# A change to a kernel

A Trainium2 kernel in Tile for eight cores. Each change is traced through the code before it is run; then its result is given, and at the end why.

## The inputs

From the reference program:

~~~python
D_MODEL = 2048
BATCH = 1
SEQ = 512
DEPTH = 1
CHUNK = 128
GM_WIDTH = D_MODEL // 4
GM_HEAD_DIM = 128
GM_HEADS = GM_WIDTH // GM_HEAD_DIM
ATT_WIDTH = D_MODEL // 4
ATT_HEAD_DIM = 64
ATT_HEADS = ATT_WIDTH // ATT_HEAD_DIM
ATT_KV_HEADS = ATT_HEADS // 4
KV_WIDTH = ATT_KV_HEADS * ATT_HEAD_DIM
WINDOW = 128
SSM_WIDTH = D_MODEL // 2
SSM_HEAD_DIM = 64
SSM_HEADS = SSM_WIDTH // SSM_HEAD_DIM
SSM_GROUPS = 2
SSM_STATE = 128
CONV_WIDTH = 4
BC_WIDTH = SSM_GROUPS * SSM_STATE
CONV_CH = SSM_WIDTH + 2 * BC_WIDTH
MIX_WIDTH = GM_WIDTH + ATT_WIDTH + SSM_WIDTH
IN_SIZES = (GM_WIDTH, GM_WIDTH, ATT_WIDTH, KV_WIDTH, KV_WIDTH, SSM_WIDTH, CONV_CH, SSM_HEADS)
IN_WIDTH = 2 * GM_WIDTH + ATT_WIDTH + 2 * KV_WIDTH + SSM_WIDTH + CONV_CH + SSM_HEADS
D_FF = 4 * D_MODEL
NEG_INF = -1e30
EPS = 1e-6
kernel_name = 'hybrid_gmlp_swa_ssd_parallel_heads'
_drawn_inputs = setup_float32
def setup_float32(seed: int = 0) -> dict:
    key = jax.random.key(0)
    ks = jax.random.split(key, 26)
    L, D = DEPTH, D_MODEL
    def nrm(k, shape, scale):
        return jax.random.normal(k, shape, jnp.float32) * scale
    dt0 = jnp.exp(jax.random.uniform(ks[15], (L, SSM_HEADS), jnp.float32, np.log(1e-3), np.log(1e-1)))
    return {
        'x': nrm(ks[0], (BATCH, SEQ, D), 1.0),
        'c': nrm(ks[1], (BATCH, D), 1.0),
        'ada_w': nrm(ks[2], (L, D, 6 * D), 0.5 * D ** -0.5),
        'ada_b': nrm(ks[3], (L, 6 * D), 0.02),
        'norm1_g': 1.0 + nrm(ks[4], (L, D), 0.05),
        'w_in': nrm(ks[5], (L, D, IN_WIDTH), D ** -0.5),
        'gm_ln_g': 1.0 + nrm(ks[6], (L, GM_HEADS, GM_HEAD_DIM), 0.05),
        'gm_ln_b': nrm(ks[7], (L, GM_HEADS, GM_HEAD_DIM), 0.02),
        'gm_ws': nrm(ks[8], (L, GM_HEADS, CHUNK, CHUNK), CHUNK ** -0.5),
        'gm_bs': 1.0 + nrm(ks[9], (L, GM_HEADS, CHUNK), 0.05),
        'gm_norm_g': 1.0 + nrm(ks[10], (L, GM_WIDTH), 0.05),
        'attn_sinks': nrm(ks[11], (L, ATT_HEADS), 0.5),
        'attn_norm_g': 1.0 + nrm(ks[12], (L, ATT_WIDTH), 0.05),
        'conv_w': nrm(ks[13], (L, CONV_WIDTH, CONV_CH), CONV_WIDTH ** -0.5),
        'conv_b': nrm(ks[14], (L, CONV_CH), 0.02),
        'dt_bias': dt0 + jnp.log(-jnp.expm1(-dt0)),
        'a_log': jnp.log(jax.random.uniform(ks[16], (L, SSM_HEADS), jnp.float32, 1.0, 16.0)),
        'd_skip': 1.0 + nrm(ks[17], (L, SSM_HEADS), 0.1),
        'ssm_norm_g': 1.0 + nrm(ks[18], (L, SSM_WIDTH), 0.05),
        'w_out': nrm(ks[19], (L, MIX_WIDTH, D), MIX_WIDTH ** -0.5),
        'norm2_g': 1.0 + nrm(ks[20], (L, D), 0.05),
        'w_mlp1': nrm(ks[21], (L, D, D_FF), D ** -0.5),
        'w_mlp2': nrm(ks[22], (L, D_FF, D), D_FF ** -0.5),
        'final_norm_g': 1.0 + nrm(ks[23], (D,), 0.05),
    }
def setup_float32(seed=0):
    import zlib
    import numpy as np
    out = dict(_drawn_inputs(seed))
    spreads = {}
    factors = {'norm1_g': 3.137,
     'gm_ln_g': 104.527,
     'gm_ln_b': 200.0,
     'gm_bs': 74.667,
     'gm_norm_g': 7.046,
     'attn_sinks': 31.707,
     'attn_norm_g': 8.0,
     'conv_b': 8.0,
     'd_skip': 116.938,
     'ssm_norm_g': 5.164,
     'norm2_g': 5.097}
    for name, (base, spread) in spreads.items():
        noise = np.random.default_rng([zlib.crc32(name.encode()), seed]).standard_normal(out[name].shape)
        drawn = base * np.exp(spread * noise) if base else spread * noise
        out[name] = __import__('jax').numpy.asarray(drawn.astype(out[name].dtype))
    for name, factor in factors.items():
        out[name] = (out[name] * factor).astype(out[name].dtype)
    return out
def setup_inputs():
    return {k: jnp.asarray(v).astype(jnp.bfloat16) for k, v in setup_float32(0).items()}
~~~

## The kernel

This version passes the check below. Parts that the changes do not touch are left out, as marked.

~~~python
from concourse import mybir
import concourse.bass as bass
from concourse.masks import make_identity
BF = mybir.dt.bfloat16
F32 = mybir.dt.float32
ALU = mybir.AluOpType
ACTF = mybir.ActivationFunctionType
AX = mybir.AxisListType
CORES8 = ("core_a", "core_b", "hbm")
D = 2048
T = 512
NCH = 4
PAY2 = 128 + 4
PAY3 = 256 + 2
PAY5 = 128 + 1
OFF_U, OFF_V, OFF_Q, OFF_K, OFF_VA, OFF_Z, OFF_X = 0, 512, 1024, 1536, 1664, 1792, 2816
OFF_B = OFF_X + 1024
OFF_C = OFF_B + 256
OFF_DT = OFF_X + 1536
def input_shard_spec():
    return {
        "c": (None, CORES8),
        "ada_w": (None, CORES8, None),
        "gm_ln_g": (None, ("core_a", "core_b"), "hbm"),
        "gm_ln_b": (None, ("core_a", "core_b"), "hbm"),
        "gm_ws": (None, ("core_a", "core_b"), None, None),
        "gm_bs": (None, ("core_a", "core_b"), None),
        "gm_norm_g": (None, CORES8),
        "attn_norm_g": (None, CORES8),
        "attn_sinks": (None, CORES8),
        "dt_bias": (None, CORES8),
        "a_log": (None, CORES8),
# ... lines 33 to 40 left out
def kernel(tc, ins, outs):
    nc = tc.nc
    V, S, P, PE = nc.vector, nc.scalar, nc.gpsimd, nc.tensor
    G8 = [list(range(8))]
    out_ap = outs[0]
    ins = {k: v[tuple(slice(None) for _ in v.shape)] for k, v in ins.items()}
    spid = nc.sync.partition_id()
    gpid = nc.gpsimd.partition_id()
    vpid = nc.vector.partition_id()
# ... lines 50 to 55 left out
    ):
        _n = [0]
        def pt(shape, dt, name):
            return perm.tile(shape, dt, name=name)
        def acc(dt=F32):
            return psa.tile([128, 512] if dt == F32 else [128, 1024], dt, name="acc", tag="acc")
        def mps(dt=F32):
            return psm.tile([128, 512] if dt == F32 else [128, 1024], dt, name="mps", tag="mps")
        pools = {"cur": tmp, "tmp": tmp}
        WO_TAGS = {"rsm", "xssq", "xrs", "s4", "r4", "rb"}
        SYNC = mybir.DependencyInfo(mybir.DependencyClass.Sync, mybir.DependencyReason.DATA)
        def tt(shape, dt, name, bufs=2):
            pool = tmp if name in WO_TAGS else pools["cur"]
            return pool.tile(shape, dt, name=name, tag=name, bufs=bufs)
        chain = []
        def load(out, in_, after=None):
            d = nc.sync.dma_start(out=out, in_=in_)
            if after is not None:
                tc.add_manual_dep(d.ins, after.ins.name, SYNC, reason="exchange first")
            if len(chain) >= 2:
                tc.add_manual_dep(d.ins, chain[-2].ins.name, SYNC, reason="bounded loads")
            chain.append(d)
            return d
        crow = pt([2, 128], BF, "crow")
        nc.sync.dma_start(out=crow[:], in_=ins["c"][0].rearrange("(r p) -> r p", p=128))
        xr = r0.tile([128, 4, D], BF, name="xr", offset=16384)
        for t in range(4):
            nc.sync.dma_start(out=xr[:, t], in_=ins["x"][0, t * 128:(t + 1) * 128, :])
        adaw = ins["ada_w"][0].rearrange("(k p) n -> p k n", p=128)
        ada1 = r0.tile([128, 2, 4096], BF, name="ada1", offset=0)
        for k in range(2):
            nc.sync.dma_start(out=ada1[:, k], in_=adaw[:, k, 0:4096])
        modr = pt([128, 8, 32], F32, "modr")
        modr2 = pt([128, 8, 64], F32, "modr2")
        e1r = pt([128, 8, T], BF, "e1r")
        e2r = [pt([128, 8, 2 * PAY2], F32, f"e2r{c}") for c in range(2)]
        e3r = [pt([128, 8, PAY3], F32, f"e3r{c}") for c in range(2)]
        w2a = pt([128, 8, 1024], BF, "w2a")
        wo = pt([128, 16, 256], BF, "wo")
        ph1_cm = tc.sbuf_pool(name="ph1", bufs=1)
        ph1 = ph1_cm.__enter__()
        tmp1_cm = tc.sbuf_pool(name="tmp1", bufs=2)
        pools["cur"] = tmp1_cm.__enter__()
        ident = pt([128, 128], BF, "ident")
        make_identity(nc, ident[:])
        RT = ph1.tile([128, 128], BF, name="RT")
        V.memset(RT[:], 0.0)
        P.dma_start(out=RT[0:16], in_=ins["norm1_g"][0].rearrange("(r p) -> r p", p=128))
        P.dma_start(out=RT[16:112], in_=ins["ada_b"][0].rearrange("(r p) -> r p", p=128))
        RT2 = ph1.tile([16, 128], BF, name="RT2")
# ... lines 106 to 111 left out
        def wtile(name):
            return ph1.tile([128, 16, 128], BF, name=name)
        wUQ, wV, wX, wZ, wX1 = [wtile(n) for n in ("wUQ", "wV", "wX", "wZ", "wX1")]
        wdt = ph1.tile([128, 16, 2], BF, name="wdt")
        P.memset(wX1[:, :, 64:128], 0.0)
        vx = (spid // 2) * 128 + (1 - spid % 2) * 64
        half = (spid // 2) % 2
        nc.sync.dma_start(out=wX1[:, :, 0:64], in_=win[:, :, bass.ds(half * 256 + (spid // 4) * 128 + (spid % 2) * 64 + OFF_B, 64)])
        nc.sync.dma_start(out=wX1[:, :, bass.ds((spid % 2) * 32 + 64, 32)], in_=win[:, :, bass.ds(half * 128 + (spid // 4) * 64 + (spid % 2) * 32 + OFF_K, 32)])
        hv = ph1.tile([128, 3, 2], BF, name="hv")
        sinkb = ph1.tile([128, 1], BF, name="sinkb")
        RT3 = ph1.tile([8, 128], BF, name="RT3")
        V.memset(RT3[:], 0.0)
        wsr = ph1.tile([128, 128], BF, name="wsr")
        lbr = ph1.tile([1, 128], BF, name="lbr")
        V.memset(lbr[:], 0.0)
        bsr = ph1.tile([1, 128], BF, name="bsr")
        fgr = pt([128, 256], BF, "fgr")
        nc.sync.dma_start(out=hv[:, 0], in_=ins["dt_bias"].to_broadcast([128, 2]))
        nc.sync.dma_start(out=hv[:, 1], in_=ins["a_log"].to_broadcast([128, 2]))
        cneg = pt([128, 8], F32, "cneg")
        V.memset(cneg[:], -0.5)
# ... lines 134 to 138 left out
        V.memset(onec[:], 1.0)
        onesb = pt([128, 128], BF, "onesb")
        V.memset(onesb[:], 1.0)
        selg = pt([128, 2], BF, "selg")
        V.memset(selg[:], 0.0)
        V.memset(selg[0:64, 0:1], 1.0)
        V.memset(selg[64:128, 1:2], 1.0)
        amask = ph1.tile([128, 260], BF, name="amask")
        V.memset(amask[:], 0.0)
        dmask = ph1.tile([128, 4, 128], BF, name="dmask")
# ... lines 149 to 153 left out
        def rsqrt(out, ssq, n, eps, w):
            m = tt([128, 8], F32, "rsm")
            V.tensor_scalar(out=m[:, 0:w], in0=ssq, scalar1=1.0 / n, scalar2=eps, op0=ALU.mult, op1=ALU.add)
            P.tensor_tensor(out=out, in0=m[:, 0:w], in1=cneg[:, 0:w], op=ALU.pow)
        EN = mybir.EngineType
        man = tc.manual_schedule(engines={EN.PE, EN.DVE, EN.Activation, EN.Pool})
        man.__enter__()
        pc = mps(BF)
        PE.transpose(pc[:, 0:2], crow[:], ident[0:2, 0:2])
        cact = pt([128, 2], BF, "cact")
        cth = pt([128, 2], F32, "cth")
        S.activation(cth[:], pc[:, 0:2], ACTF.Tanh, scale=0.5)
        cT = pt([128, 2], F32, "cT")
        S.activation(cT[:], pc[:, 0:2], ACTF.Copy, scale=0.5)
        V.scalar_tensor_tensor(out=cact[:], in0=cth[:], scalar=1.0, in1=cT[:], op0=ALU.add, op1=ALU.mult)
        hT = ph1.tile([128, 16, T], BF, name="hT")
        modp1 = pt([128, 32], F32, "modp1")
        mk0 = pt([128, 32], F32, "mk0")
        pm1 = [None]
        def x_stats(t):
            ssq = tt([128, 1], F32, "xssq", 4)
            jv = tt([128, 16, 128], BF, "mx")[:].rearrange("p a b -> p (a b)")
            if t == 1:
                V.scalar_tensor_tensor(out=jv, in0=xr[:, t], scalar=1.0, in1=xr[:, t], op0=ALU.mult, op1=ALU.mult, accum_out=ssq[:])
            else:
                S.activation(jv, xr[:, t], ACTF.Square, accum_out=ssq[:])
            return ssq
        def x_rstd(ssq):
            rs = tt([128, 1], F32, "xrs", 4)
            rsqrt(rs[:], ssq[:], D, 1e-6, 1)
            return rs
        def x_scale(t, rs):
            V.tensor_scalar(out=xr[:, t], in0=xr[:, t], scalar1=rs[:], scalar2=None, op0=ALU.mult)
        def x_transpose(t):
            for half in range(2):
                px = mps(BF)
                for i in range(8):
                    k = half * 8 + i
                    PE.transpose(px[:, i * 128:(i + 1) * 128], xr[:, t, k * 128:(k + 1) * 128], ident[:])
                dst = hT[:, half * 8:half * 8 + 8, t * 128:(t + 1) * 128]
                srcv = px[:].rearrange("p (k q) -> p k q", q=128)
                if half == 0:
                    V.tensor_copy(dst, srcv)
                else:
                    S.copy(dst, srcv)
        def ada_first(k):
            if k == 0:
                pm1[0] = acc()
            pm = pm1[0]
            for j in range(32):
                PE.matmul(pm[:, k * 32 + j:k * 32 + j + 1], lhsT=ada1[:, k, j * 128:(j + 1) * 128], rhs=cact[:, k:k + 1], start=True, stop=True)
            if k == 0:
                V.tensor_copy(mk0[:], pm[:, 0:32])
                return None
            return V.tensor_add(modp1[:], mk0[:], pm[:, 32:64])
# ... lines 209 to 226 left out
        RTT = pt([128, 128], F32, "RTT")
# ... lines 228 to 234 left out
        RTH = pt([128, 16], F32, "RTH")
        V.tensor_copy(RTH[:, 4:8], RTT2[:, 4:8])
        V.tensor_scalar(out=RTH[:, 0:4], in0=RTT2[:, 0:4], scalar1=0.5, scalar2=None, op0=ALU.mult)
        V.tensor_scalar(out=RTH[:, 8:9], in0=RTT2[:, 8:9], scalar1=0.5, scalar2=None, op0=ALU.mult)
        pwm = acc()
# ... lines 240 to 243 left out
        def gather(dst, src, sem):
            inc = cc.remote_dma_broadcast_einops(dst[:], src[:], remote_sem=cc.sems[sem], repeat="R p f -> S p R f")
            cc.wait_inc(cc.sems[sem], inc, acquire=[dst[:]])
        gather(modr, modp1, 0)
        dgw = ph1.tile([128, 9, 128], BF, name="dgw")
# ... lines 249 to 268 left out
        for q in range(2):
            ad = r0.tile([128, 2, 4096], BF, name=f"adq{q}", offset=16384 * q)
# ... lines 271 to 274 left out
        xo = ph1.tile([128, 4, 256], BF, name="xo")
# ... lines 276 to 279 left out
        def single(shape, dt, name):
            return ph1.tile(shape, dt, name=name)
        def silu(dst, src, **kw):
            S.activation(dst, src, ACTF.Silu, **kw)
        def ck(c):
            return slice(c * 128, (c + 1) * 128)
# ... lines 286 to 295 left out
        V.tensor_reduce(out=mod1[:], in_=modr[:].rearrange("p r f -> p f r"), axis=AX.X, op=ALU.add)
        V.tensor_add(mod1[:], mod1[:], RTT[:, 16:48])
        G1 = pt([128, 16], F32, "G1")
        V.scalar_tensor_tensor(out=G1[:], in0=mod1[:, 16:32], scalar=1.0, in1=RTT[:, 0:16], op0=ALU.add, op1=ALU.mult)
# ... lines 300 to 305 left out
        def proj_T(w, p=None, ks=range(16)):
            if p is None:
                p = acc()
            for k in ks:
                PE.matmul(p[:], lhsT=w[:, k], rhs=hT[:, k], start=(k == 0), stop=(k == 15))
            return p
        def proj_tok(w, p, cs):
            for c in cs:
                for k in range(16):
                    PE.matmul(p[:, ck(c)], lhsT=hT[:, k, ck(c)], rhs=w[:, k], start=(k == 0), stop=(k == 15))
# ... lines 316 to 323 left out
        def dt_part(cs):
            for c in cs:
                for k in range(16):
                    PE.matmul(pdt[:, 2 * c:2 * c + 2], lhsT=hT[:, k, ck(c)], rhs=wdt[:, k], start=(k == 0), stop=(k == 15))
# ... lines 328 to 337 left out
        V.tensor_tensor(out=dtp[:], in0=pdt[:, 0:8].rearrange("p (c h) -> p c h", h=2), in1=hv[:, 0].unsqueeze(1).to_broadcast([128, 4, 2]), op=ALU.add)
        ax = single([128, 4, 2], F32, "ax")
        V.tensor_scalar(out=ax[:], in0=dtp[:], scalar1=-1.0, scalar2=None, op0=ALU.mult)
        V.tensor_tensor(out=ax[:], in0=ax[:], in1=dtp[:], op=ALU.min)
# ... lines 342 to 348 left out
        V.scalar_tensor_tensor(out=dt[:], in0=dtp[:], scalar=0.0, in1=ax[:], op0=ALU.max, op1=ALU.add)
        da = single([128, 4, 2], F32, "da")
        V.scalar_tensor_tensor(out=da[:], in0=dt[:], scalar=-1.0, in1=arep[:].unsqueeze(1).to_broadcast([128, 4, 2]), op0=ALU.mult, op1=ALU.mult)
# ... lines 352 to 362 left out
        V.tensor_scalar(out=nacs[:], in0=pcs[:, 0:8], scalar1=-1.0, scalar2=None, op0=ALU.mult)
# ... lines 364 to 378 left out
        def decays(b):
            par = pars[b]
            S.activation(cdec[:, 4 * b:4 * b + 4], par[:].rearrange("p (a b) -> p a b", a=4)[:, :, 127], ACTF.Exp)
            for i in range(4):
                g = 4 * b + i
                S.activation(Db[:, g], par[:, i * 128:(i + 1) * 128], ACTF.Exp, bias=nacs[:, g:g + 1])
# ... lines 385 to 390 left out
        V.scalar_tensor_tensor(out=xs[:].rearrange("p c h q -> p (c h q)"), in0=xth[:], scalar=1.0, in1=pxs[:], op0=ALU.add, op1=ALU.mult)
# ... lines 392 to 395 left out
        V.tensor_tensor(out=xdt[:], in0=xsv, in1=dt[:].rearrange("p a b -> p (a b)").unsqueeze(2).to_broadcast([128, 8, 64]), op=ALU.mult)
# ... lines 397 to 415 left out
        L = single([128, 8, 128], BF, "L")
        def make_L(b):
            V.tensor_tensor(out=L[:, 4 * b:4 * b + 4].rearrange("p (c h) l -> p c h l", h=2), in0=pcb[:, b * 256:(b + 1) * 256].rearrange("p (c l) -> p c l", c=2).unsqueeze(2).to_broadcast([128, 2, 2, 128]), in1=Db[:, 4 * b:4 * b + 4].rearrange("p (c h) l -> p c h l", h=2), op=ALU.mult)
        xd2 = single([128, 6, 64], BF, "xd2")
        V.tensor_tensor(out=xd2[:], in0=xdt[:, 0:6], in1=Db[:, 0:6, 127:128].to_broadcast([128, 6, 64]), op=ALU.mult)
# ... lines 421 to 424 left out
        V.tensor_tensor(out=wsT[:], in0=pr[:, 128:256], in1=trif[:], op=ALU.mult)
# ... lines 426 to 452 left out
        py = mps()
# ... lines 454 to 465 left out
        V.tensor_tensor(out=y[:].rearrange("p (c h) q -> p c h q", h=2), in0=xs[:], in1=hv[:, 2].unsqueeze(1).unsqueeze(3).to_broadcast([128, 4, 2, 64]), op=ALU.mult)
        V.tensor_tensor(out=y[:], in0=y[:], in1=py[:].rearrange("p (g q) -> p g q", g=8), op=ALU.add)
        modp2 = pt([128, 64], F32, "modp2")
        def ada_rest(q):
            ad = ads[q]
            pm = mps()
            for j in range(32):
                for k in range(2):
                    PE.matmul(pm[:, j:j + 1], lhsT=ad[:, k, j * 128:(j + 1) * 128], rhs=cact[:, k:k + 1], start=(k == 0), stop=(k == 1))
            S.copy(modp2[:, q * 32:(q + 1) * 32], pm[:, 0:32])
# ... lines 476 to 487 left out
        def gate_stats(h):
            for c in (2 * h, 2 * h + 1):
                st6 = tt([128, 6], F32, "st6")
                V.bn_stats(out=st6[:], in_=v2[:, c])
                V.bn_aggr(out=mv[:, c], in_=st6[:])
            rsqrt(rv4[:, 2 * h:2 * h + 2], mv[:, 2 * h:2 * h + 2, 1], 1.0, 1e-5, 2)
        def attn_out(h):
            po = mps()
            for c in (2 * h, 2 * h + 1):
                for b in range(J0[c] // 128, 2):
                    PE.matmul(po[:, (c % 2) * 128:(c % 2 + 1) * 128], lhsT=bv[:, c - 1 + b, 64:192], rhs=pTs[h][:, (c % 2) * 256 + b * 128:(c % 2) * 256 + (b + 1) * 128], start=(b == J0[c] // 128), stop=(b == 1))
            S.copy(ga[64:128, 2 * h:2 * h + 2], po[64:128, 0:256].rearrange("p (c t) -> p c t", c=2))
        vns = single([128, NCH, 128], BF, "vns")
        def gate_norm(h):
            for c in (2 * h, 2 * h + 1):
                V.tensor_scalar(out=vns[:, c], in0=v2[:, c], scalar1=mv[:, c, 0:1], scalar2=rv4[:, c:c + 1], op0=ALU.subtract, op1=ALU.mult)
        def gate(h):
            cs = slice(2 * h, 2 * h + 2)
            pg = mps()
            for c in (2 * h, 2 * h + 1):
                PE.matmul(pg[:, (c % 2) * 128:(c % 2 + 1) * 128], lhsT=vns[:, c], rhs=wsT[:], start=True, stop=True)
            V.scalar_tensor_tensor(out=gt[0:64, cs], in0=pg[0:64, 0:256].rearrange("p (c t) -> p c t", c=2), scalar=RTT3[0:64, 4:5], in1=gconst[0:64].unsqueeze(1).to_broadcast([64, 2, 128]), op0=ALU.mult, op1=ALU.add)
            V.tensor_tensor(out=ga[0:64, cs], in0=gt[0:64, cs], in1=u2[0:64, h * 256:(h + 1) * 256].rearrange("p (c t) -> p c t", c=2), op=ALU.mult)
        sqs = {}
        def ga_sq(h):
            sq = sqs[h] = tt([128, 2, 128], BF, "sq")
            V.tensor_tensor(out=sq[:], in0=ga[:, 2 * h:2 * h + 2], in1=ga[:, 2 * h:2 * h + 2], op=ALU.mult)
            pv = payp[h][:].rearrange("p (c w) -> p c w", c=2)
            V.tensor_scalar(out=pv[:, :, 64:128].bitcast(BF), in0=ga[:, 2 * h:2 * h + 2], scalar1=RTT3[:, 2:3], scalar2=None, op0=ALU.mult)
        def ga_pay(h):
            pv = payp[h][:].rearrange("p (c w) -> p c w", c=2)
            pst = mps()
            for c in range(2):
                PE.matmul(pst[:, 2 * c:2 * c + 2], lhsT=sqs[h][:, c], rhs=selg[:], start=True, stop=True)
            V.tensor_copy(pv[:, :, 128:130], pst[:, 0:4].rearrange("p (c s) -> p c s", c=2))
        def z_silu(h):
            cs = slice(2 * h, 2 * h + 2)
            silu(zs[:, cs], pZs[h][:, 0:256].rearrange("p (c f) -> p c f", c=2))
        def z_mul(h):
            cs = slice(2 * h, 2 * h + 2)
            V.tensor_tensor(out=yb[:, cs], in0=yv[:, cs], in1=zs[:, cs], op=ALU.mult)
        def z_pay(h):
            pyt = mps(BF)
            for c in range(2):
                PE.transpose(pyt[:, c * 128:(c + 1) * 128], yb[:, 2 * h + c], ident[:])
            pv = payp[h][:].rearrange("p (c w) -> p c w", c=2)
            for c in (2 * h, 2 * h + 1):
                yj = tt([128, 128], BF, "yj")
                S.activation(yj[:], yb[:, c], ACTF.Square, accum_out=yss[:, c:c + 1])
            V.tensor_scalar(out=pv[:, :, 0:64].bitcast(BF), in0=pyt[:, 0:256].rearrange("p (c f) -> p c f", c=2), scalar1=RTT3[:, 3:4], scalar2=None, op0=ALU.mult)
            return V.tensor_tensor(out=pv[:, :, 130:132], in0=gsel[:].unsqueeze(1).to_broadcast([128, 2, 2]), in1=yss[:, 2 * h:2 * h + 2].unsqueeze(2).to_broadcast([128, 2, 2]), op=ALU.mult)
        v2 = single([128, NCH, 128], F32, "v2")
        pZs = [None, None]
        def proj_pair(w, p, c):
            for k in range(16):
                PE.matmul(p[:, (c % 2) * 128:(c % 2 + 1) * 128], lhsT=hT[:, k, ck(c)], rhs=w[:, k], start=(k == 0), stop=(k == 15))
        def v_pair(h):
            pV = acc()
            proj_pair(wV, pV, 2 * h)
            proj_pair(wV, pV, 2 * h + 1)
            S.activation(v2[:, 2 * h:2 * h + 2].rearrange("p a b -> p (a b)"), pV[:, 0:256], ACTF.Gelu_apprx_tanh)
        v_pair(0)
        prw = mps()
        PE.matmul(prw[0:1, 0:128], lhsT=onec[:], rhs=wsT[:], start=True, stop=True)
        rw = single([1, 128], BF, "rw")
        V.tensor_copy(rw[:], prw[0:1, 0:128])
        S.activation(u2[:], uq[0:64], ACTF.Gelu_apprx_tanh)
        v_pair(1)
        warm2 = single([128, 1], F32, "warm2")
# ... lines 557 to 559 left out
        for h in range(2):
            ppt = mps(BF)
            lo = J0[2 * h]
            for c in (2 * h, 2 * h + 1):
                for b in range(J0[c] // 128, 2):
                    PE.transpose(ppt[:, (c % 2) * 256 + b * 128:(c % 2) * 256 + (b + 1) * 128], prob[:, c, b * 128:(b + 1) * 128], ident[:])
            pT = single([128, 512], BF, f"pT{h}")
            V.tensor_copy(pT[:, lo:512], ppt[:, lo:512])
            pTs.append(pT)
        gate_norm(0)
        pyo = mps()
        for c in range(1, NCH):
            for h in range(2):
                PE.matmul(pyo[:, (c - 1) * 128:c * 128], lhsT=sel[0:64, 2 + h, ck(c)], rhs=Sb[:, c - 1, h], start=(h == 0), stop=(h == 1))
        pgc = mps()
        PE.matmul(pgc[:, 0:128], lhsT=lbr[:], rhs=rw[:], start=True, stop=False)
        PE.matmul(pgc[:, 0:128], lhsT=onesb[0:1, :], rhs=bsr[:], start=False, stop=True)
        gconst = single([128, 128], F32, "gconst")
        V.tensor_copy(gconst[:], pgc[:, 0:128])
        yo = single([128, 6, 64], F32, "yo")
        V.tensor_tensor(out=yo[:], in0=pyo[:, 0:384].rearrange("p (g q) -> p g q", g=6), in1=eacs[:].rearrange("p a b -> p (a b)")[:, 2:8].unsqueeze(2).to_broadcast([128, 6, 64]), op=ALU.mult)
        V.tensor_tensor(out=y[:, 2:8], in0=y[:, 2:8], in1=yo[:], op=ALU.add)
        pZs[0] = acc()
        proj_pair(wZ, pZs[0], 0)
        proj_pair(wZ, pZs[0], 1)
# ... lines 585 to 594 left out
        gate_norm(1)
        pZs[1] = acc()
        proj_pair(wZ, pZs[1], 2)
        attn_out(1)
# ... lines 599 to 602 left out
        warm3 = pt([128, 1], F32, "warm3")
        S.activation(warm3[:], epst[:], ACTF.Sqrt)
        z_mul(1)
        ada_rest(1)
# ... lines 607 to 610 left out
        w1h = [r0.tile([128, 8, 1024], BF, name=f"w1{kh}", offset=16384 * kh) for kh in range(2)]
        w1v = ins["w_mlp1"][0].rearrange("(k p) n -> p k n", p=128)
        for n, (kh, q) in enumerate(((0, 0), (0, 1), (1, 0), (1, 1), (0, 2), (1, 2), (0, 3), (1, 3))):
            load(w1h[kh][:, :, 256 * q:256 * (q + 1)], w1v[:, 8 * kh:8 * kh + 8, 256 * q:256 * (q + 1)], after=e2i if n == 2 else None)
        w2v = ins["w_mlp2"][0].rearrange("(k p) n -> p k n", p=128)
        for q in range(2):
            for kh in range(2):
                load(w2a[:, 4 * kh:4 * kh + 4, 512 * q:512 * (q + 1)], w2v[:, 4 * kh:4 * kh + 4, 512 * q:512 * (q + 1)])
        xT = pt([128, 2, T], BF, "xT")
        pxo = mps(BF)
        for i in range(2):
            for t in range(4):
                PE.transpose(pxo[:, i * 512 + t * 128:i * 512 + (t + 1) * 128], xo[:, t, i * 128:(i + 1) * 128], ident[:])
        S.copy(xT[:], pxo[:].rearrange("p (a t) -> p a t", a=2))
        tmp1_cm.__exit__(None, None, None)
        ph1_cm.__exit__(None, None, None)
        ph2_cm = tc.sbuf_pool(name="ph2", bufs=1)
        ph2 = ph2_cm.__enter__()
        tmp2_cm = tc.sbuf_pool(name="tmp2", bufs=2)
        pools["cur"] = tmp2_cm.__enter__()
        w2b = ph2.tile([128, 8, 1024], BF, name="w2b")
# ... lines 632 to 634 left out
        x1 = ph2.tile([128, 2, 2, 256], F32, name="x1")
        x1tok = ph2.tile([128, NCH, 256], BF, name="x1tok")
        def wprep(p):
            ev = e2r[p][:].rearrange("p r (c w) -> p r c w", c=2)
            s8 = tt([128, 2, 4], F32, "s4")
            V.tensor_reduce(out=s8[:], in_=ev[:, :, :, 128:132].rearrange("p r c s -> p c s r"), axis=AX.X, op=ALU.add)
            r8 = tt([128, 2, 4], F32, "r4")
            S.activation(r8[:], s8[:], ACTF.Sqrt, scale=1.0 / 512, bias=epst[:])
            rb = tt([128, 2, 4], BF, "rb")
            with nc.allow_low_precision("bf16 rstd, as the bf16 activations it scales"):
                V.reciprocal(rb[:], r8[:])
            return rb
        def wrows(rb):
            prs = mps()
            for i in range(2):
                for c in range(2):
                    PE.matmul(prs[:, i * 256 + c * 128:i * 256 + (c + 1) * 128], lhsT=rb[:, c, 2 + i:3 + i].to_broadcast([128, 128]), rhs=ident[:], start=True, stop=True)
            rag = tt([128, 2, 2, 64], BF, "rag")
            V.tensor_copy(rag[:], rb[:, :, 0:2].unsqueeze(3).to_broadcast([128, 2, 2, 64]))
            pra = mps()
            for c in range(2):
                PE.matmul(pra[:, c * 128:(c + 1) * 128], lhsT=rag[:, c].rearrange("p a b -> p (a b)"), rhs=ident[:], start=True, stop=True)
            rs = tt([128, 2, 2, 128], BF, "rrs")
            S.copy(rs[:].rearrange("p a b c -> p (a b c)"), prs[:])
            ra = tt([128, 2, 128], BF, "rra")
            S.copy(ra[:].rearrange("p a b -> p (a b)"), pra[:, 0:256])
            return rs, ra
        def wscale(p, rs, ra):
            ev = e2r[p][:].rearrange("p r (c w) -> p r c w", c=2)
            mx = tt([128, 16, 2, 128], BF, "mx", 2)
            bvw = ev[:, :, :, 0:128].bitcast(BF)
            for g in range(2):
                V.tensor_tensor(out=mx[:, 4 * g:4 * g + 4], in0=bvw[:, 4 * g:4 * g + 4, :, 0:128], in1=rs[:, g].unsqueeze(1).to_broadcast([128, 4, 2, 128]), op=ALU.mult)
            for g in range(2):
                V.tensor_tensor(out=mx[:, 8 + 4 * g:12 + 4 * g], in0=bvw[:, 4 * g:4 * g + 4, :, 128:256], in1=ra[:].unsqueeze(1).to_broadcast([128, 4, 2, 128]), op=ALU.mult)
            return mx
        def wmm(p, mx, po, ks):
            for k in ks:
                for i in range(2):
                    PE.matmul(po[i][:, 0:256], lhsT=wo[:, k, i * 128:(i + 1) * 128], rhs=mx[:, k].rearrange("p c t -> p (c t)"), start=(k == 0), stop=(k == 15))
        def wfin_a(p, po):
            pay = ph2.tile([128, PAY3], F32, name=f"pay3{p}")
            payb = pay[:, 0:256].bitcast(BF)
            sq = ph2.tile([128, 2, 256], BF, name=f"sq3{p}")
            for i in range(2):
                V.scalar_tensor_tensor(out=x1[:, p, i], in0=po[i][:, 0:256], scalar=g1o[:, i:i + 1], in1=xT[:, i, p * 256:(p + 1) * 256], op0=ALU.mult, op1=ALU.add)
                S.activation(sq[:, i], x1[:, p, i], ACTF.Square)
                V.tensor_scalar(out=payb[:, i * 256:(i + 1) * 256], in0=x1[:, p, i], scalar1=G2[:, i:i + 1], scalar2=None, op0=ALU.mult)
            return pay, sq
        def wfin_b(p, pay, sq):
            pst = mps()
            for c in range(2):
                for i in range(2):
                    PE.matmul(pst[:, c:c + 1], lhsT=sq[:, i, c * 128:(c + 1) * 128], rhs=onec[:], start=(i == 0), stop=(i == 1))
            V.tensor_copy(pay[:, 256:258], pst[:, 0:2])
            gather(e3r[p], pay, 6 + p)
        def x1_tokens(p):
            x1b = ph2.tile([128, 2, 256], BF, name=f"x1b{p}")
            S.copy(x1b[:], x1[:, p])
            pxt = mps(BF)
            for c in range(2):
                for i in range(2):
                    PE.transpose(pxt[:, c * 256 + i * 128:c * 256 + (i + 1) * 128], x1b[:, i, c * 128:(c + 1) * 128], ident[:])
            V.tensor_copy(x1tok[:, 2 * p:2 * p + 2], pxt[:, 0:512].rearrange("p (c f) -> p c f", c=2))
        pb1 = mps()
        b1h = pt([128, 8], F32, "b1h")
        def b1_part(kh, fs):
            for f in fs:
                for k in range(8):
                    PE.matmul(pb1[:, f:f + 1], lhsT=w1h[kh][:, k, f * 128:(f + 1) * 128], rhs=sh2[:, kh * 8 + k:kh * 8 + k + 1], start=(k == 0), stop=(k == 7))
        po0 = [acc() for _ in range(2)]
        rb0 = wprep(0)
        pwm = acc()
        for i in range(4):
            PE.matmul(pwm[:], lhsT=ident[:], rhs=wo[:, 0:2], start=True, stop=True)
        mx0 = wscale(0, *wrows(rb0))
        wmm(0, mx0, po0, range(16))
        rb1 = wprep(1)
        mod2 = pt([128, 4, 16], F32, "mod2")
        V.tensor_reduce(out=mod2[:].rearrange("p a b -> p (a b)"), in_=modr2[:].rearrange("p r f -> p f r"), axis=AX.X, op=ALU.add)
        V.tensor_add(mod2[:].rearrange("p a b -> p (a b)"), mod2[:].rearrange("p a b -> p (a b)"), RTT[:, 48:112])
        modo = pt([128, 4, 2], F32, "modo")
        V.tensor_copy(modo[:], mod2[:, :, bass.ds(vpid * 2, 2)])
        g1o = modo[:, 0]
        G2 = pt([128, 2], F32, "G2")
        V.scalar_tensor_tensor(out=G2[:], in0=modo[:, 2], scalar=1.0, in1=RTT3[:, 0:2], op0=ALU.add, op1=ALU.mult)
        sh2 = pt([128, 16], BF, "sh2")
        V.tensor_copy(sh2[:], mod2[:, 1])
        row1 = wrows(rb1)
        f0 = wfin_a(0, po0)
        wfin_b(0, *f0)
        mx1 = wscale(1, *row1)
        po1 = [acc() for _ in range(2)]
        wmm(1, mx1, po1, range(16))
        f1 = wfin_a(1, po1)
        b1c = pt([128, 8], F32, "b1c")
        tmp2_cm.__exit__(None, None, None)
        ph3_cm = tc.sbuf_pool(name="ph3", bufs=1)
        ph3 = ph3_cm.__enter__()
        tmp3_cm = tc.sbuf_pool(name="tmp3", bufs=2)
        pools["cur"] = tmp3_cm.__enter__()
        e4r = [ph3.tile([128, 8, 256], BF, name=f"e4r{c}") for c in range(NCH)]
        e5r = [ph3.tile([128, 8, PAY5], F32, name=f"e5r{c}") for c in range(NCH)]
        rsq2 = ph2.tile([128, NCH], F32, name="rsq2")
        def mlp1(p):
            rv = e3r[p][:, :, 0:256].bitcast(BF)
            ss = tt([128, 2], F32, "ss3")
            V.tensor_reduce(out=ss[:], in_=e3r[p][:, :, 256:258].rearrange("p r s -> p s r"), axis=AX.X, op=ALU.add)
            ms = tt([128, 2], F32, "ms3")
            V.tensor_scalar(out=ms[:], in0=ss[:], scalar1=1.0 / D, scalar2=1e-6, op0=ALU.mult, op1=ALU.add)
            V.reciprocal(rsq2[:, 2 * p:2 * p + 2], ms[:])
            sr = tt([128, 2], BF, "sr3")
            S.activation(sr[:], ms[:], ACTF.Sqrt)
            hid = hids[p] = tt([128, 8, 256], BF, "hid")
            rr = tt([128, 256], F32, "rr1")
            for f in range(8):
                ph = acc()
                for k in range(16):
                    PE.matmul(ph[:, 0:256], lhsT=w1h[k // 8][:, k % 8, f * 128:(f + 1) * 128], rhs=rv[:, k // 2, (k % 2) * 256:(k % 2 + 1) * 256], start=(k == 0), stop=(k == 15))
                if f == 0:
                    prr = mps()
                    for c in range(2):
                        PE.matmul(prr[:, c * 128:(c + 1) * 128], lhsT=sr[:, c:c + 1].to_broadcast([128, 128]), rhs=ident[:], start=True, stop=True)
                    S.copy(rr[:], prr[:, 0:256])
                if p == 0:
                    pb1 = mps()
                    for k in range(16):
                        PE.matmul(pb1[:, 0:1], lhsT=w1h[k // 8][:, k % 8, f * 128:(f + 1) * 128], rhs=sh2[:, k:k + 1], start=(k == 0), stop=(k == 15))
                    S.copy(b1c[:, f:f + 1], pb1[:, 0:1])
                rl = tt([128, 256], F32, "rl")
                V.scalar_tensor_tensor(out=rl[:], in0=rr[:], scalar=b1c[:, f:f + 1], in1=ph[:, 0:256], op0=ALU.mult, op1=ALU.add)
                V.scalar_tensor_tensor(out=hid[:, f], in0=rl[:], scalar=0.0, in1=rl[:], op0=ALU.max, op1=ALU.mult)
                yield
        def mlp2(c, hid, between):
            mo = tt([128, 2048], BF, "mo")
            for n in range(4):
                pq = acc()
                w2 = w2a if n < 2 else w2b
                for k in range(8):
                    PE.matmul(pq[:], lhsT=hid[:, k, (c % 2) * 128:(c % 2 + 1) * 128], rhs=w2[:, k, (n % 2) * 512:(n % 2 + 1) * 512], start=(k == 0), stop=(k == 7))
                if c == NCH - 1 and n == 3:
                    V.tensor_copy(mo[:, 1536:1792], pq[:, 0:256])
                    S.copy(mo[:, 1792:2048], pq[:, 256:512])
                elif n % 2 == 0:
                    V.tensor_copy(mo[:, n * 512:(n + 1) * 512], pq[:])
                else:
                    S.copy(mo[:, n * 512:(n + 1) * 512], pq[:])
                for f in between.get(n, ()):
                    f()
            inc = cc2.remote_dma_broadcast_einops(e4r[c][:], mo[:].rearrange("p (s f) -> p s f", s=8), remote_sem=cc2.sems[c], rearrange="R p S f -> S p R f")
            cc2.wait_inc(cc2.sems[c], inc, acquire=[e4r[c][:]])
        def finish(c):
            if c == NCH - 1:
                ps = mps()
                for r in range(8):
                    PE.matmul(ps[:, 0:256], lhsT=ident[:], rhs=e4r[c][:, r], start=(r == 0), stop=(r == 7))
            else:
                ps = tt([128, 4, 256], F32, "psum4", 1)
                V.tensor_tensor(out=ps[:], in0=e4r[c][:, 0:4], in1=e4r[c][:, 4:8], op=ALU.add)
                V.tensor_tensor(out=ps[:, 0:2], in0=ps[:, 0:2], in1=ps[:, 2:4], op=ALU.add)
                V.tensor_tensor(out=ps[:, 0], in0=ps[:, 0], in1=ps[:, 1], op=ALU.add)
                ps = ps[:, 0]
            t1 = tt([128, 256], F32, "f1")
            V.scalar_tensor_tensor(out=t1[:], in0=ps[:, 0:256], scalar=rsq2[:, c:c + 1], in1=g2rep[:], op0=ALU.mult, op1=ALU.mult)
            V.tensor_tensor(out=t1[:], in0=t1[:], in1=x1tok[:, c], op=ALU.add)
            pay = tt([128, PAY5], F32, "pay5")
            jk = tt([128, 256], BF, "jk5")
            S.activation(jk[:], t1[:], ACTF.Square, accum_out=pay[:, 128:129])
            V.tensor_tensor(out=pay[:, 0:128].bitcast(BF), in0=t1[:], in1=fgr[:], op=ALU.mult)
            inc = cc2.remote_dma_broadcast_einops(e5r[c][:], pay[:], remote_sem=cc2.sems[4 + c], repeat="R p f -> S p R f")
            cc2.wait_inc(cc2.sems[4 + c], inc, acquire=[e5r[c][:]])
        def store(c):
            ss = tt([128, 1], F32, "ss5")
            V.tensor_reduce(out=ss[:], in_=e5r[c][:, :, 128:129].rearrange("p r s -> p s r"), axis=AX.X, op=ALU.add)
            r1 = tt([128, 1], F32, "r5")
            S.activation(r1[:], ss[:], ACTF.Sqrt, scale=1.0 / D, bias=epst[:])
            V.reciprocal(r1[:], r1[:])
            ot = tt([128, 8, 256], BF, "ot", 2)
            if c < NCH - 1:
                V.tensor_scalar(out=ot[:], in0=e5r[c][:, :, 0:128].bitcast(BF), scalar1=r1[:], scalar2=None, op0=ALU.mult)
                nc.sync.dma_start(out=out_ap[0, c * 128:(c + 1) * 128, :], in_=ot[:].rearrange("p r f -> p (r f)"))
            else:
                V.tensor_scalar(out=ot[:, 0:5], in0=e5r[c][:, 0:5, 0:128].bitcast(BF), scalar1=r1[:], scalar2=None, op0=ALU.mult)
                S.activation(ot[:, 5:8], e5r[c][:, 5:8, 0:128].bitcast(BF), ACTF.Copy, scale=r1[:])
                nc.sync.dma_start(out=out_ap[0, c * 128:(c + 1) * 128, 0:1280], in_=ot[:, 0:5].rearrange("p r f -> p (r f)"))
                nc.scalar.dma_start(out=out_ap[0, c * 128:(c + 1) * 128, 1280:2048], in_=ot[:, 5:8].rearrange("p r f -> p (r f)"))
        hids = {}
        first = mlp1(0)
        next(first)
        wfin_b(1, *f1)
        x1_tokens(0)
        g2rep = pt([128, 256], F32, "g2rep")
        pgr = mps()
        for i in range(2):
            dg = ph2.tile([128, 128], BF, name=f"dg{i}")
            V.tensor_scalar(out=dg[:], in0=ident[:], scalar1=modo[:, 3, i:i + 1], scalar2=None, op0=ALU.mult)
            PE.matmul(pgr[:, i * 128:(i + 1) * 128], lhsT=onesb[:], rhs=dg[:], start=True, stop=True)
        V.tensor_copy(g2rep[:], pgr[:, 0:256])
        next(first)
        x1_tokens(1)
        for _ in first:
            pass
        cc_cm.__exit__(None, None, None)
        cc2_cm = tc.collective(replica_groups=G8, shared_outs=[e[:] for e in e4r] + [e[:] for e in e5r], sems=8)
        cc2 = cc2_cm.__enter__()
        for _ in mlp1(1):
            pass
        mlp2(0, hids[0], {})
        mlp2(1, hids[0], {1: [lambda: finish(0)]})
        mlp2(2, hids[1], {0: [lambda: store(0)], 1: [lambda: finish(1)]})
        mlp2(3, hids[1], {0: [lambda: store(1)], 1: [lambda: finish(2)]})
        store(2)
        finish(NCH - 1)
        store(NCH - 1)
        man.__exit__(None, None, None)
        cc2_cm.__exit__(None, None, None)
        tmp3_cm.__exit__(None, None, None)
# ... lines 852 to 854 left out
~~~

## The check

Each version is built for the chip and then run in the instruction-level simulator with its race detector on. The run must end, and the outputs must be finite and agree with the reference within bounds. A version can fail by a data race, a semaphore race, a deadlock, NaN or inf, wrong values, a read of memory that it has not written, or a refusal by the build. The simulator fills memory that was never written with NaN and refuses most reads of bytes that still belong to an earlier tile. Tile gives a tile its slot at its first write; tiles of one tag take their slots in the order in which the code first writes them, while other ready work may be reordered; a deadlock over slots is found when the kernel is built.

## Change 1, to the kernel above

~~~diff
--- before.py
+++ after.py
@@ -11,7 +11,7 @@
 T = 512
 NCH = 4
 PAY2 = 128 + 4
-PAY3 = 256 + 2
+PAY3 = 2 * 129 + 2
 PAY5 = 128 + 1
 OFF_U, OFF_V, OFF_Q, OFF_K, OFF_VA, OFF_Z, OFF_X = 0, 512, 1024, 1536, 1664, 1792, 2816
 OFF_B = OFF_X + 1024
@@ -674,19 +674,20 @@
                     PE.matmul(po[i][:, 0:256], lhsT=wo[:, k, i * 128:(i + 1) * 128], rhs=mx[:, k].rearrange("p c t -> p (c t)"), start=(k == 0), stop=(k == 15))
         def wfin_a(p, po):
             pay = ph2.tile([128, PAY3], F32, name=f"pay3{p}")
-            payb = pay[:, 0:256].bitcast(BF)
+            payb = pay[:, 0:258].bitcast(BF)
+            V.tensor_copy(payb.rearrange("p (i t) -> p i t", i=2)[:, :, 256], modo[:, 1])
             sq = ph2.tile([128, 2, 256], BF, name=f"sq3{p}")
             for i in range(2):
                 V.scalar_tensor_tensor(out=x1[:, p, i], in0=po[i][:, 0:256], scalar=g1o[:, i:i + 1], in1=xT[:, i, p * 256:(p + 1) * 256], op0=ALU.mult, op1=ALU.add)
                 S.activation(sq[:, i], x1[:, p, i], ACTF.Square)
-                V.tensor_scalar(out=payb[:, i * 256:(i + 1) * 256], in0=x1[:, p, i], scalar1=G2[:, i:i + 1], scalar2=None, op0=ALU.mult)
+                V.tensor_scalar(out=payb[:, i * 258:i * 258 + 256], in0=x1[:, p, i], scalar1=G2[:, i:i + 1], scalar2=None, op0=ALU.mult)
             return pay, sq
         def wfin_b(p, pay, sq):
             pst = mps()
             for c in range(2):
                 for i in range(2):
                     PE.matmul(pst[:, c:c + 1], lhsT=sq[:, i, c * 128:(c + 1) * 128], rhs=onec[:], start=(i == 0), stop=(i == 1))
-            V.tensor_copy(pay[:, 256:258], pst[:, 0:2])
+            V.tensor_copy(pay[:, 258:260], pst[:, 0:2])
             gather(e3r[p], pay, 6 + p)
         def x1_tokens(p):
             x1b = ph2.tile([128, 2, 256], BF, name=f"x1b{p}")
@@ -718,8 +719,8 @@
         g1o = modo[:, 0]
         G2 = pt([128, 2], F32, "G2")
         V.scalar_tensor_tensor(out=G2[:], in0=modo[:, 2], scalar=1.0, in1=RTT3[:, 0:2], op0=ALU.add, op1=ALU.mult)
-        sh2 = pt([128, 16], BF, "sh2")
-        V.tensor_copy(sh2[:], mod2[:, 1])
+        g2b = pt([128, 16], BF, "g2b")
+        V.tensor_copy(g2b[:], mod2[:, 3])
         row1 = wrows(rb1)
         f0 = wfin_a(0, po0)
         wfin_b(0, *f0)
@@ -727,7 +728,6 @@
         po1 = [acc() for _ in range(2)]
         wmm(1, mx1, po1, range(16))
         f1 = wfin_a(1, po1)
-        b1c = pt([128, 8], F32, "b1c")
         tmp2_cm.__exit__(None, None, None)
         ph3_cm = tc.sbuf_pool(name="ph3", bufs=1)
         ph3 = ph3_cm.__enter__()
@@ -737,9 +737,9 @@
         e5r = [ph3.tile([128, 8, PAY5], F32, name=f"e5r{c}") for c in range(NCH)]
         rsq2 = ph2.tile([128, NCH], F32, name="rsq2")
         def mlp1(p):
-            rv = e3r[p][:, :, 0:256].bitcast(BF)
+            rv = e3r[p][:, :, 0:258].bitcast(BF)
             ss = tt([128, 2], F32, "ss3")
-            V.tensor_reduce(out=ss[:], in_=e3r[p][:, :, 256:258].rearrange("p r s -> p s r"), axis=AX.X, op=ALU.add)
+            V.tensor_reduce(out=ss[:], in_=e3r[p][:, :, 258:260].rearrange("p r s -> p s r"), axis=AX.X, op=ALU.add)
             ms = tt([128, 2], F32, "ms3")
             V.tensor_scalar(out=ms[:], in0=ss[:], scalar1=1.0 / D, scalar2=1e-6, op0=ALU.mult, op1=ALU.add)
             V.reciprocal(rsq2[:, 2 * p:2 * p + 2], ms[:])
@@ -747,60 +747,66 @@
             S.activation(sr[:], ms[:], ACTF.Sqrt)
             hid = hids[p] = tt([128, 8, 256], BF, "hid")
             rr = tt([128, 256], F32, "rr1")
-            for f in range(8):
-                ph = acc()
+            phs = [None] * 8
+            def up(f):
+                phs[f] = acc()
                 for k in range(16):
-                    PE.matmul(ph[:, 0:256], lhsT=w1h[k // 8][:, k % 8, f * 128:(f + 1) * 128], rhs=rv[:, k // 2, (k % 2) * 256:(k % 2 + 1) * 256], start=(k == 0), stop=(k == 15))
-                if f == 0:
-                    prr = mps()
-                    for c in range(2):
-                        PE.matmul(prr[:, c * 128:(c + 1) * 128], lhsT=sr[:, c:c + 1].to_broadcast([128, 128]), rhs=ident[:], start=True, stop=True)
-                    S.copy(rr[:], prr[:, 0:256])
-                if p == 0:
-                    pb1 = mps()
-                    for k in range(16):
-                        PE.matmul(pb1[:, 0:1], lhsT=w1h[k // 8][:, k % 8, f * 128:(f + 1) * 128], rhs=sh2[:, k:k + 1], start=(k == 0), stop=(k == 15))
-                    S.copy(b1c[:, f:f + 1], pb1[:, 0:1])
+                    o = (k % 2) * 258
+                    PE.matmul(phs[f][:, 0:257], lhsT=w1h[k // 8][:, k % 8, f * 128:(f + 1) * 128], rhs=rv[:, k // 2, o:o + 257], start=(k == 0), stop=(k == 15))
+            def act(f):
+                b1 = tt([128, 1], F32, "b1")
+                V.tensor_copy(b1[:], phs[f][:, 256:257])
                 rl = tt([128, 256], F32, "rl")
-                V.scalar_tensor_tensor(out=rl[:], in0=rr[:], scalar=b1c[:, f:f + 1], in1=ph[:, 0:256], op0=ALU.mult, op1=ALU.add)
+                V.scalar_tensor_tensor(out=rl[:], in0=rr[:], scalar=b1[:], in1=phs[f][:, 0:256], op0=ALU.mult, op1=ALU.add)
                 V.scalar_tensor_tensor(out=hid[:, f], in0=rl[:], scalar=0.0, in1=rl[:], op0=ALU.max, op1=ALU.mult)
+            up(0)
+            up(1)
+            prr = mps()
+            for c in range(2):
+                PE.matmul(prr[:, c * 128:(c + 1) * 128], lhsT=sr[:, c:c + 1].to_broadcast([128, 128]), rhs=ident[:], start=True, stop=True)
+            S.copy(rr[:], prr[:, 0:256])
+            act(0)
+            act(1)
+            yield
+            for f in range(2, 8):
+                up(f)
+                act(f)
                 yield
         def mlp2(c, hid, between):
             mo = tt([128, 2048], BF, "mo")
             for n in range(4):
-                pq = acc()
                 w2 = w2a if n < 2 else w2b
-                for k in range(8):
-                    PE.matmul(pq[:], lhsT=hid[:, k, (c % 2) * 128:(c % 2 + 1) * 128], rhs=w2[:, k, (n % 2) * 512:(n % 2 + 1) * 512], start=(k == 0), stop=(k == 7))
-                if c == NCH - 1 and n == 3:
-                    V.tensor_copy(mo[:, 1536:1792], pq[:, 0:256])
-                    S.copy(mo[:, 1792:2048], pq[:, 256:512])
-                elif n % 2 == 0:
-                    V.tensor_copy(mo[:, n * 512:(n + 1) * 512], pq[:])
-                else:
-                    S.copy(mo[:, n * 512:(n + 1) * 512], pq[:])
+                parts = ((0, 256), (256, 512)) if c == NCH - 1 and n == 3 else ((0, 512),)
+                for a, b in parts:
+                    pq = acc()
+                    for k in range(8):
+                        PE.matmul(pq[:, a:b], lhsT=hid[:, k, (c % 2) * 128:(c % 2 + 1) * 128], rhs=w2[:, k, (n % 2) * 512 + a:(n % 2) * 512 + b], start=(k == 0), stop=(k == 7))
+                    o = slice(n * 512 + a, n * 512 + b)
+                    V.scalar_tensor_tensor(out=mo[:, o], in0=pq[:, a:b], scalar=rsq2[:, c:c + 1], in1=g2f[:, o], op0=ALU.mult, op1=ALU.mult)
                 for f in between.get(n, ()):
                     f()
             inc = cc2.remote_dma_broadcast_einops(e4r[c][:], mo[:].rearrange("p (s f) -> p s f", s=8), remote_sem=cc2.sems[c], rearrange="R p S f -> S p R f")
             cc2.wait_inc(cc2.sems[c], inc, acquire=[e4r[c][:]])
         def finish(c):
             if c == NCH - 1:
-                ps = mps()
+                pwm = acc()
+                for i in range(12):
+                    PE.matmul(pwm[:], lhsT=ident[:], rhs=w2a[:, 0, 0:512], start=True, stop=True)
+                t1 = mps()
+                PE.matmul(t1[:, 0:256], lhsT=ident[:], rhs=x1tok[:, c], start=True, stop=False)
                 for r in range(8):
-                    PE.matmul(ps[:, 0:256], lhsT=ident[:], rhs=e4r[c][:, r], start=(r == 0), stop=(r == 7))
+                    PE.matmul(t1[:, 0:256], lhsT=ident[:], rhs=e4r[c][:, r], start=False, stop=(r == 7))
             else:
                 ps = tt([128, 4, 256], F32, "psum4", 1)
                 V.tensor_tensor(out=ps[:], in0=e4r[c][:, 0:4], in1=e4r[c][:, 4:8], op=ALU.add)
                 V.tensor_tensor(out=ps[:, 0:2], in0=ps[:, 0:2], in1=ps[:, 2:4], op=ALU.add)
-                V.tensor_tensor(out=ps[:, 0], in0=ps[:, 0], in1=ps[:, 1], op=ALU.add)
-                ps = ps[:, 0]
-            t1 = tt([128, 256], F32, "f1")
-            V.scalar_tensor_tensor(out=t1[:], in0=ps[:, 0:256], scalar=rsq2[:, c:c + 1], in1=g2rep[:], op0=ALU.mult, op1=ALU.mult)
-            V.tensor_tensor(out=t1[:], in0=t1[:], in1=x1tok[:, c], op=ALU.add)
+                V.tensor_tensor(out=ps[:, 0], in0=ps[:, 0], in1=x1tok[:, c], op=ALU.add)
+                t1 = tt([128, 256], F32, "f1")
+                V.tensor_tensor(out=t1[:], in0=ps[:, 0], in1=ps[:, 1], op=ALU.add)
             pay = tt([128, PAY5], F32, "pay5")
             jk = tt([128, 256], BF, "jk5")
-            S.activation(jk[:], t1[:], ACTF.Square, accum_out=pay[:, 128:129])
-            V.tensor_tensor(out=pay[:, 0:128].bitcast(BF), in0=t1[:], in1=fgr[:], op=ALU.mult)
+            S.activation(jk[:], t1[:, 0:256], ACTF.Square, accum_out=pay[:, 128:129])
+            V.tensor_tensor(out=pay[:, 0:128].bitcast(BF), in0=t1[:, 0:256], in1=fgr[:], op=ALU.mult)
             inc = cc2.remote_dma_broadcast_einops(e5r[c][:], pay[:], remote_sem=cc2.sems[4 + c], repeat="R p f -> S p R f")
             cc2.wait_inc(cc2.sems[4 + c], inc, acquire=[e5r[c][:]])
         def store(c):
@@ -810,27 +816,22 @@
             S.activation(r1[:], ss[:], ACTF.Sqrt, scale=1.0 / D, bias=epst[:])
             V.reciprocal(r1[:], r1[:])
             ot = tt([128, 8, 256], BF, "ot", 2)
-            if c < NCH - 1:
-                V.tensor_scalar(out=ot[:], in0=e5r[c][:, :, 0:128].bitcast(BF), scalar1=r1[:], scalar2=None, op0=ALU.mult)
-                nc.sync.dma_start(out=out_ap[0, c * 128:(c + 1) * 128, :], in_=ot[:].rearrange("p r f -> p (r f)"))
-            else:
-                V.tensor_scalar(out=ot[:, 0:5], in0=e5r[c][:, 0:5, 0:128].bitcast(BF), scalar1=r1[:], scalar2=None, op0=ALU.mult)
-                S.activation(ot[:, 5:8], e5r[c][:, 5:8, 0:128].bitcast(BF), ACTF.Copy, scale=r1[:])
-                nc.sync.dma_start(out=out_ap[0, c * 128:(c + 1) * 128, 0:1280], in_=ot[:, 0:5].rearrange("p r f -> p (r f)"))
-                nc.scalar.dma_start(out=out_ap[0, c * 128:(c + 1) * 128, 1280:2048], in_=ot[:, 5:8].rearrange("p r f -> p (r f)"))
+            for h, q in ((0, nc.sync), (1, nc.scalar if c == NCH - 1 else nc.sync)):
+                V.tensor_scalar(out=ot[:, 4 * h:4 * h + 4], in0=e5r[c][:, 4 * h:4 * h + 4, 0:128].bitcast(BF), scalar1=r1[:], scalar2=None, op0=ALU.mult)
+                q.dma_start(out=out_ap[0, c * 128:(c + 1) * 128, 1024 * h:1024 * (h + 1)], in_=ot[:, 4 * h:4 * h + 4].rearrange("p r f -> p (r f)"))
         hids = {}
+        g2f = ph2.tile([128, 2048], BF, name="g2f")
         first = mlp1(0)
         next(first)
         wfin_b(1, *f1)
         x1_tokens(0)
-        g2rep = pt([128, 256], F32, "g2rep")
-        pgr = mps()
-        for i in range(2):
-            dg = ph2.tile([128, 128], BF, name=f"dg{i}")
-            V.tensor_scalar(out=dg[:], in0=ident[:], scalar1=modo[:, 3, i:i + 1], scalar2=None, op0=ALU.mult)
-            PE.matmul(pgr[:, i * 128:(i + 1) * 128], lhsT=onesb[:], rhs=dg[:], start=True, stop=True)
-        V.tensor_copy(g2rep[:], pgr[:, 0:256])
-        next(first)
+        for q in range(4):
+            pgr = mps()
+            for j in range(4):
+                PE.matmul(pgr[:, j * 128:(j + 1) * 128], lhsT=g2b[:, 4 * q + j:4 * q + j + 1].to_broadcast([128, 128]), rhs=ident[:], start=True, stop=True)
+            S.copy(g2f[:, q * 512:(q + 1) * 512], pgr[:])
+            if q == 1:
+                next(first)
         x1_tokens(1)
         for _ in first:
             pass
~~~

### Trace

1. The diff, in order.
 - `PAY3` goes from 258 to 260 words, which resizes `e3r[p]` and `pay3{p}`.
 - `wfin_a`: `payb` covers words 0:258. A new strided copy of `modo[:, 1]` goes into it, and the x1 blocks start at bf16 columns 0 and 258.
 - `wfin_b`: statistics move to words 258:260.
 - `sh2` becomes `g2b` (from `mod2[:, 3]`), and `b1c` goes.
 - `mlp1`: 257-column matmuls, `up`/`act`, new tag `b1`, and no `pb1` chain.
 - `mlp2`: gate and `rsq2` are applied at evacuation, and the last block is split over two `acc` tiles.
 - `finish`: x1 is added in PSUM for the last chunk, with 12 warm matmuls. Otherwise it is added on the Vector engine.
 - `store`: two halves of four ranks.
 - `g2f` [128, 2048] BF replaces `g2rep` and `dg`.

2. Names. `modo` is written by `V.tensor_copy(modo[:], mod2[:, :, bass.ds(vpid * 2, 2)])` before `wfin_a(0, po0)`, so the new copy has its source. `g2b` is written before `g2f` is built. `sh2` survives only inside `b1_part`, which no printed line calls, so the missing name is never looked up. The outer `pb1` and `b1h` stay unwritten and unread.

3. Layout of the payload, by hand. `payb = pay[:, 0:258].bitcast(BF)` has 516 columns. `"p (i t) -> p i t", i=2` gives t = 258. Index 256 selects columns 256 (i=0) and 514 (i=1), a [128, 2] destination for the [128, 2] source.
 The scale writes `payb[:, i * 258:i * 258 + 256]`: columns 0..255 and 258..513.
 Statistics fill words 258 and 259, which are columns 516..519.
 Written columns are therefore 0..256, 258..514 and 516..519. Columns 257 and 515 are left: the upper half of word 128 (bytes 514-515) and of word 257 (bytes 1030-1031) on each partition.

4. Does anything read those two columns? The matmul's `rv[:, k // 2, o:o + 257]` with o = 0 or 258 reads 0..256 and 258..514, so it skips both. The transfer does not: `gather(e3r[p], pay, 6 + p)` passes `src[:]`, all 260 F32 words, to `remote_dma_broadcast_einops`. Words 128 and 257 go out whole.
 Does another line write the gap? `pay` is fresh in each call, named `pay30` and `pay31`. No memset names it, and every printed write is listed in step 3. Nothing writes it.

5. What do the gap bytes hold? `pay` is a `ph2` tile, and `ph2` opens after `ph1_cm.__exit__` and `tmp1_cm.__exit__`. The bytes are therefore either reused from an earlier tile or never written. The check refuses most reads of the first kind and fills the second with NaN; a read of unwritten memory is itself a failure.
 Before the change, columns 0..511 plus two statistics words filled all 258 words, so this transfer had no hole. `payp` is likewise sliced without a gap: 0:64, 64:128, 128:130, 130:132. The first faulty read is in `wfin_b(0, *f0)`, and it happens on all eight cores. If this read were tolerated, the matmul's slices would keep the stray halves out of the results.

6. Bias arithmetic. Core r sends shift columns 2r and 2r+1, and `k // 2`, `k % 2` pick the same pair for features k·128+p. Column 256 of `phs[f]` becomes the sum that `pb1` used to form. The output is 257 fp32 columns = 1028 bytes, inside one 2 KiB bank. The first matmul has start at k=0 and the last stops at k=15. `b1` is copied by the Vector engine out of PSUM to F32, then used as an SBUF scalar. Values agree.

7. Slots in `mlp1`: `up(0)`, `up(1)` hold two `acc` tiles, while earlier code held two `po0` tiles plus `pwm`. `prr` follows on PE, and `rr` is copied before `act(0)`. For f=2 to 7, each `up` is followed by its `act`, which frees the bank. The `acc` buffer count is left out, but demand does not exceed the earlier pattern. No cyclic wait appears: `act(0)` and `act(1)` need only `e3r[0]`, sent by `wfin_b(0)` before this code.

8. `g2f`: `lhsT=g2b[:, col].to_broadcast([128, 128])` with identity gives the gate of feature n in every row. For q=0..3, four 128-wide pieces fill 512 columns. `S.copy` fills 0:512 through 1536:2048. All is written before `mlp2(0, ...)`. `next(first)` at q=1 issues `up(2)` between, with no dependence on `g2f`.

9. `mlp2`: for c=3, n=3 the slices are 0:256 and 256:512 in separate `acc` tiles, each with its own start and stop, so neither clears the other's accumulation bits. The evacuation has one PSUM tensor, `g2f` in SBUF and an SBUF scalar. The Trainium skill's PSUM page permits one PSUM tensor input per Vector instruction. Multiplying by the same per-token `rsq2` and per-feature gate before the sum over cores equals doing so after it, apart from bf16 rounding.

10. `finish(3)`: x1 opens the group with start=True, then eight ranks with start=False, stop at r=7. The warm matmuls use another `acc` tile, hence another bank. The Square activation and the Vector multiply both read `t1`'s bank; Tile serialises two engines on one bank. For c=0..2, `ps[:, 0] + x1tok` then `+ ps[:, 1]` is the same sum reordered. In `store`, halves 0:4 and 4:8 cover all eight ranks and 2048 columns.

11. Space: `g2f` adds 4096 bytes against 1024 + 512 + 32 removed, with about 128 more for the two `e3r` tiles. The total cannot be formed from the printed lines.

12. Weighing. Layout, arithmetic, banks and ordering hold up. The one fault is the payload hole: bf16 columns 257 and 515 have no writer, yet `src[:]` reads them at `wfin_b(0)` on every schedule. The remaining doubt is whether the check judges a transfer's read like an engine's, since no compute consumes those halves. The forecast is a failure by reading unwritten or foreign bytes.

Verdict before the run: it reads memory that it has not written, or goes out of bounds (chance of passing: 27 in 100).

### Result

The version read memory that it had not written, or went out of bounds.

~~~text
concourse.bass_interp.WorkerFailure: Worker process crashed during simulation: 2 (exit code 1), 3 (exit code 1), 4 (exit code 1), 5 (exit code 1), 6 (exit code 1), 7 (exit code 1), 8 (exit code 1)
Worker 2 raised RuntimeError: Attempt to read data for sbuf tensor pay30_1332 (id: 159) accessed memory that's potentially conflicting with
- dmask_191 (line 148, id: 41)
(The other workers' errors are in this exception's `raised`, and on stderr.)
~~~

## Trying a fix

Steps 3 to 5 found this fault. The tensor in the message, pay30_1332, is `pay` from `wfin_a(0, po0)`; its unwritten bf16 columns 257 and 515 lie over bytes of `dmask_191`, a tile of the closed `ph1` pool. One more shift column per block supplies both writers.

~~~diff
--- before.py
+++ after.py
@@ -676,5 +676,5 @@
             pay = ph2.tile([128, PAY3], F32, name=f"pay3{p}")
             payb = pay[:, 0:258].bitcast(BF)
-            V.tensor_copy(payb.rearrange("p (i t) -> p i t", i=2)[:, :, 256], modo[:, 1])
+            V.tensor_copy(payb.rearrange("p (i t) -> p i t", i=2)[:, :, 256:258], modo[:, 1].unsqueeze(2).to_broadcast([128, 2, 2]))
             sq = ph2.tile([128, 2, 256], BF, name=f"sq3{p}")
             for i in range(2):
~~~

The copy now writes columns 256, 257, 514 and 515, so with the x1 blocks and the two statistics words all 260 words of `pay30` and `pay31` are written before `gather` reads them. The matmuls still read 257 columns and skip the duplicate. No tile grows, and no instruction is added. What remains is a fault beyond the first exchange, in the new `mlp2`, `finish` or `store`; none is visible in the printed lines, so a pass is likely. Chance of passing: 88 in 100.

The patched version passed the check.

The run confirms that writers for columns 257 and 515 close the refusal; the patched version was not run on a chip. "lie over bytes of `dmask_191`" says too much of both columns: the message shows a conflict, not which hole met it. The patch cures the fault and gives up no overlap or part of the change. A memset of those two columns in `wfin_a` would also do.

## Why change 1 failed

The rule, stated under "The check", is that most reads of bytes still belonging to an earlier tile are refused; this one was, although no later consumer uses them. Before the change the two x1 blocks adjoined, so the sent tile had no hole.

On a chip the fault would be harmless (not run): `rv[:, k // 2, o:o + 257]` skips those columns, and the sums read only words 258 and 259.

The trace in hindsight. The forecast was right. Steps 3 to 5 decided it, and their columns and bytes recount correctly.

Step 7 is false at "need only `e3r[0]`": `up` also reads the `w1h` loads, and `rr` needs `ident`; no cycle follows from that. Its "held two `po0` tiles plus `pwm`" is false too: a tile takes its slot at its first write, and the last matmul into `pwm` comes before `wmm(0, mx0, po0, range(16))` first writes `po0`, so the three are not held together. Two tiles still match `up(0)` and `up(1)`.

The doubt in step 12, whether a transfer's read is judged like an engine's, is very likely settled: it is. Step 7 rested on a left-out buffer count and step 11 on a total it could not form; the run of the patched version shows that both build. No second fault showed.

To carry over. When a packed payload gains padding or a single extra column, list the written columns of the whole tile and compare them with what the transfer sends, since `src[:]` also reads the holes that the consumers skip.
